# Staging of the repeated sample rows and slot numbers in PSUM at the start of the mixture-of-experts loop

A Trainium2 kernel in raw Bass, reviewed for correctness before it was run.

## The reference

~~~python
import jax, jax.numpy as jnp
from jax import lax
import numpy as np
D_MODEL = 1024
BATCH = 1
SEQ = 256
DEPTH = 1
DEC_BATCH = 8
DEC_SEQ = 1
PAST_LEN = 2048
PAGE_SIZE = 128
D_RNN = D_MODEL
RNN_HEADS = 16
RNN_BLOCK = D_RNN // RNN_HEADS
CONV_W = 4
RG_C = 8.0
SSD_EXPAND = 2
D_INNER = SSD_EXPAND * D_MODEL
SSD_HEAD_DIM = 64
SSD_HEADS = D_INNER // SSD_HEAD_DIM
SSD_GROUPS = 4
HEADS_PER_GROUP = SSD_HEADS // SSD_GROUPS
D_STATE = 128
SSD_CONV_DIM = D_INNER + 2 * SSD_GROUPS * D_STATE
CHUNK = 128
N_EXPERTS = 32
TOP_K = 4
D_EXPERT = D_MODEL
SWIGLU_LIMIT = 7.0
SWIGLU_ALPHA = 1.702
EXPERT_BLOCK = 128
EPS = 1e-6
IN_SPLITS = (D_RNN,
             2 * D_RNN,
             2 * D_RNN + D_INNER,
             2 * D_RNN + D_INNER + SSD_CONV_DIM,
             2 * D_RNN + D_INNER + SSD_CONV_DIM + SSD_HEADS,
             2 * D_RNN + D_INNER + SSD_CONV_DIM + SSD_HEADS + D_MODEL)
N_IN = IN_SPLITS[-1] + D_MODEL
kernel_name = 'hybrid_rglru_ssd_moe_step'
def rmsnorm(x, g):
    xf = x.astype(jnp.float32)
    y = xf * lax.rsqrt(jnp.mean(xf * xf, axis=-1, keepdims=True) + EPS)
    return (y * g.astype(jnp.float32)).astype(x.dtype)
def causal_conv(x, buf, w, b):
    xx = jnp.concatenate([buf.astype(x.dtype), x], axis=1)
    c = x.shape[-1]
    y = lax.conv_general_dilated(xx, w[:, None, :].astype(x.dtype), window_strides=(1,), padding='VALID',
                                 dimension_numbers=('NWC', 'WIO', 'NWC'), feature_group_count=c)
    return y + b.astype(x.dtype), xx[:, -(CONV_W - 1):].astype(buf.dtype)
def rg_lru(x, h0, w_rg, b_rg, w_ig, b_ig, lam):
    bsz, L, _ = x.shape
    xb = x.reshape(bsz, L, RNN_HEADS, RNN_BLOCK)
    r = jax.nn.sigmoid(jnp.einsum('blhi,hij->blhj', xb, w_rg) + b_rg).reshape(bsz, L, D_RNN)
    i = jax.nn.sigmoid(jnp.einsum('blhi,hij->blhj', xb, w_ig) + b_ig).reshape(bsz, L, D_RNN)
    log_a = (-RG_C * r.astype(jnp.float32)) * jax.nn.softplus(-lam.astype(jnp.float32))
    a = jnp.exp(log_a)
    mult = jnp.sqrt(-jnp.expm1(2.0 * log_a))
    bt = mult * (i * x).astype(jnp.float32)
    def combine(lhs, rhs):
        a1, b1 = lhs
        a2, b2 = rhs
        return a1 * a2, a2 * b1 + b2
    a_cum, b_cum = lax.associative_scan(combine, (a, bt), axis=1)
    h = a_cum * h0.astype(jnp.float32)[:, None] + b_cum
    return h.astype(x.dtype), h[:, -1].astype(h0.dtype)
def ssd_chunked(x, dt, A, Bm, Cm, s0):
    b, L = x.shape[:2]
    q = min(CHUNK, L)
    nc = -(-L // q)
    pad = nc * q - L
    padf = lambda t: jnp.pad(t, [(0, 0), (0, pad)] + [(0, 0)] * (t.ndim - 2))
    x, dt, Bm, Cm = padf(x), padf(dt), padf(Bm), padf(Cm)
    x = x.reshape(b, nc, q, SSD_GROUPS, HEADS_PER_GROUP, SSD_HEAD_DIM)
    dt = dt.reshape(b, nc, q, SSD_GROUPS, HEADS_PER_GROUP)
    Bm = Bm.reshape(b, nc, q, SSD_GROUPS, D_STATE)
    Cm = Cm.reshape(b, nc, q, SSD_GROUPS, D_STATE)
    a_cum = jnp.cumsum(dt * A.reshape(SSD_GROUPS, HEADS_PER_GROUP), axis=2)
    xdt = x * dt[..., None]
    ac = jnp.moveaxis(a_cum, 2, -1)
    diff = ac[..., :, None] - ac[..., None, :]
    causal = jnp.tril(jnp.ones((q, q), dtype=bool))
    decay = jnp.exp(jnp.where(causal, diff, -jnp.inf))
    cb = jnp.einsum('bcqgn,bckgn->bcgqk', Cm, Bm)
    y_diag = jnp.einsum('bcgqk,bcghqk,bckghp->bcqghp', cb, decay, xdt)
    a_last = a_cum[:, :, -1]
    decay_st = jnp.exp(a_last[:, :, None] - a_cum)
    states = jnp.einsum('bcqgn,bcqgh,bcqghp->bcghpn', Bm, decay_st, xdt)
    def step(carry, inp):
        st, dec = inp
        return carry * dec[..., None, None] + st, carry
    s_init = s0.reshape(b, SSD_GROUPS, HEADS_PER_GROUP, SSD_HEAD_DIM, D_STATE)
    s_fin, prev = lax.scan(step, s_init, (jnp.moveaxis(states, 1, 0), jnp.moveaxis(jnp.exp(a_last), 1, 0)))
    prev = jnp.moveaxis(prev, 0, 1)
    y_off = jnp.einsum('bcqgn,bcghpn,bcqgh->bcqghp', Cm, prev, jnp.exp(a_cum))
    y = (y_diag + y_off).reshape(b, nc * q, SSD_HEADS, SSD_HEAD_DIM)[:, :L]
    return y, s_fin.reshape(b, SSD_HEADS, SSD_HEAD_DIM, D_STATE)
def mixer(u, lru_conv0, lru_h0, ssd_conv0, ssd_s0, w_in, conv_lru_w, conv_lru_b, w_rg, b_rg, w_ig, b_ig,
          lam, w_proj_a, conv_ssd_w, conv_ssd_b, dt_bias, a_log, d_skip, ssd_norm, w_proj_b, w_out):
    b, L, _ = u.shape
    proj = u @ w_in
    lru_x, lru_gate, z, xbc, dt_raw, g_a, g_b = jnp.split(proj, IN_SPLITS, axis=-1)
    xc, lru_conv1 = causal_conv(lru_x, lru_conv0, conv_lru_w, conv_lru_b)
    h, lru_h1 = rg_lru(xc, lru_h0, w_rg, b_rg, w_ig, b_ig, lam)
    branch_a = (jax.nn.gelu(lru_gate) * h) @ w_proj_a
    xbc_c, ssd_conv1 = causal_conv(xbc, ssd_conv0, conv_ssd_w, conv_ssd_b)
    xbc_c = jax.nn.silu(xbc_c).astype(jnp.float32)
    xs, Bm, Cm = jnp.split(xbc_c, [D_INNER, D_INNER + SSD_GROUPS * D_STATE], axis=-1)
    dt = jax.nn.softplus(dt_raw.astype(jnp.float32) + dt_bias.astype(jnp.float32))
    A = -jnp.exp(a_log.astype(jnp.float32))
    xh = xs.reshape(b, L, SSD_HEADS, SSD_HEAD_DIM)
    y, ssd_s1 = ssd_chunked(xh, dt, A, Bm.reshape(b, L, SSD_GROUPS, D_STATE),
                            Cm.reshape(b, L, SSD_GROUPS, D_STATE), ssd_s0.astype(jnp.float32))
    y = y + d_skip.astype(jnp.float32)[:, None] * xh
    y = y.reshape(b, L, D_INNER) * jax.nn.silu(z.astype(jnp.float32))
    yg = y.reshape(b, L, SSD_GROUPS, D_INNER // SSD_GROUPS)
    yg = yg * lax.rsqrt(jnp.mean(yg * yg, axis=-1, keepdims=True) + EPS)
    y = (yg.reshape(b, L, D_INNER) * ssd_norm.astype(jnp.float32)).astype(u.dtype)
    branch_b = y @ w_proj_b
    merged = jax.nn.sigmoid(g_a) * branch_a + jax.nn.sigmoid(g_b) * branch_b
    return merged @ w_out, (lru_conv1, lru_h1, ssd_conv1, ssd_s1.astype(ssd_s0.dtype))
def moe(u, w_router, b_router, w_gate_up, b_gate_up, w_down, b_down):
    b, L, D = u.shape
    xt = u.reshape(-1, D)
    T = xt.shape[0]
    logits = (xt @ w_router + b_router).astype(jnp.float32)
    top_v, top_i = lax.top_k(logits, TOP_K)
    gates = jax.nn.softmax(top_v, axis=-1)
    n_assign = T * TOP_K
    flat_e = top_i.reshape(-1)
    flat_g = gates.reshape(-1)
    flat_tok = jnp.arange(n_assign, dtype=jnp.int32) // TOP_K
    order = jnp.argsort(flat_e)
    sorted_e = flat_e[order]
    counts = jnp.bincount(flat_e, length=N_EXPERTS)
    padded = (counts + EXPERT_BLOCK - 1) // EXPERT_BLOCK * EXPERT_BLOCK
    pend = jnp.cumsum(padded)
    pstart = pend - padded
    ustart = jnp.cumsum(counts) - counts
    dest = pstart[sorted_e] + jnp.arange(n_assign) - ustart[sorted_e]
    n_blocks = -(-n_assign // EXPERT_BLOCK) + N_EXPERTS
    n_rows = n_blocks * EXPERT_BLOCK
    row_tok = jnp.zeros((n_rows,), jnp.int32).at[dest].set(flat_tok[order])
    row_g = jnp.zeros((n_rows,), jnp.float32).at[dest].set(flat_g[order])
    block_e = jnp.minimum(jnp.searchsorted(pend, jnp.arange(n_blocks) * EXPERT_BLOCK, side='right'),
                          N_EXPERTS - 1)
    xr = xt[row_tok].reshape(n_blocks, EXPERT_BLOCK, D)
    def expert_block(args):
        xb, e = args
        gu = xb @ w_gate_up[e] + b_gate_up[e]
        gate, up = gu[:, :D_EXPERT], gu[:, D_EXPERT:]
        gate = jnp.minimum(gate, SWIGLU_LIMIT)
        up = jnp.clip(up, -SWIGLU_LIMIT, SWIGLU_LIMIT)
        act = (up + 1.0) * (gate * jax.nn.sigmoid(SWIGLU_ALPHA * gate))
        return act @ w_down[e] + b_down[e]
    yr = lax.map(expert_block, (xr, block_e)).reshape(n_rows, D)
    y = jnp.zeros((T, D), jnp.float32).at[row_tok].add(yr.astype(jnp.float32) * row_g[:, None])
    return y.astype(u.dtype).reshape(b, L, D)
def setup_inputs(seed: int = 0) -> dict:
    key = jax.random.key(seed)
    ks = iter(jax.random.split(key, 40))
    f32 = jnp.float32
    nrm = lambda shape, scale: jax.random.normal(next(ks), shape, f32) * scale
    s = jax.random.uniform(next(ks), (DEPTH, D_RNN), f32, 0.9, 0.999) ** (1.0 / RG_C)
    lam = jnp.log(s) - jnp.log1p(-s)
    dt0 = jnp.exp(jax.random.uniform(next(ks), (DEPTH, SSD_HEADS), f32, float(np.log(1e-3)), float(np.log(1e-1))))
    dt_bias = dt0 + jnp.log(-jnp.expm1(-dt0))
    a_log = jnp.log(jax.random.uniform(next(ks), (DEPTH, SSD_HEADS), f32, 1.0, 16.0))
    return {
        'x_prompt': nrm((BATCH, SEQ, D_MODEL), 1.0),
        'x_sample': nrm((DEC_BATCH, DEC_SEQ, D_MODEL), 1.0),
        'state_lru_conv': nrm((DEPTH, DEC_BATCH, CONV_W - 1, D_RNN), 1.0),
        'state_lru_h': nrm((DEPTH, DEC_BATCH, D_RNN), 0.5),
        'state_ssd_conv': nrm((DEPTH, DEC_BATCH, CONV_W - 1, SSD_CONV_DIM), 1.0),
        'state_ssd': nrm((DEPTH, DEC_BATCH, SSD_HEADS, SSD_HEAD_DIM, D_STATE), 0.1),
        'norm_mix': 1.0 + nrm((DEPTH, D_MODEL), 0.02),
        'w_in': nrm((DEPTH, D_MODEL, N_IN), D_MODEL ** -0.5),
        'conv_lru_w': nrm((DEPTH, CONV_W, D_RNN), CONV_W ** -0.5),
        'conv_lru_b': nrm((DEPTH, D_RNN), 0.01),
        'w_rg': nrm((DEPTH, RNN_HEADS, RNN_BLOCK, RNN_BLOCK), RNN_BLOCK ** -0.5),
        'b_rg': nrm((DEPTH, RNN_HEADS, RNN_BLOCK), 0.01),
        'w_ig': nrm((DEPTH, RNN_HEADS, RNN_BLOCK, RNN_BLOCK), RNN_BLOCK ** -0.5),
        'b_ig': nrm((DEPTH, RNN_HEADS, RNN_BLOCK), 0.01),
        'lam': lam,
        'w_proj_a': nrm((DEPTH, D_RNN, D_MODEL), D_RNN ** -0.5),
        'conv_ssd_w': nrm((DEPTH, CONV_W, SSD_CONV_DIM), CONV_W ** -0.5),
        'conv_ssd_b': nrm((DEPTH, SSD_CONV_DIM), 0.01),
        'dt_bias': dt_bias,
        'a_log': a_log,
        'd_skip': 1.0 + nrm((DEPTH, SSD_HEADS), 0.02),
        'ssd_norm': 1.0 + nrm((DEPTH, D_INNER), 0.02),
        'w_proj_b': nrm((DEPTH, D_INNER, D_MODEL), D_INNER ** -0.5),
        'w_out': nrm((DEPTH, D_MODEL, D_MODEL), D_MODEL ** -0.5),
        'norm_ffn': 1.0 + nrm((DEPTH, D_MODEL), 0.02),
        'w_router': nrm((DEPTH, D_MODEL, N_EXPERTS), D_MODEL ** -0.5),
        'b_router': nrm((DEPTH, N_EXPERTS), 0.01),
        'w_gate_up': nrm((DEPTH, N_EXPERTS, D_MODEL, 2 * D_EXPERT), D_MODEL ** -0.5),
        'b_gate_up': nrm((DEPTH, N_EXPERTS, 2 * D_EXPERT), 0.01),
        'w_down': nrm((DEPTH, N_EXPERTS, D_EXPERT, D_MODEL), D_EXPERT ** -0.5),
        'b_down': nrm((DEPTH, N_EXPERTS, D_MODEL), 0.01),
        'norm_final': 1.0 + nrm((D_MODEL,), 0.02),
    }
def reference(x_prompt, x_sample, state_lru_conv, state_lru_h, state_ssd_conv, state_ssd,
              norm_mix, w_in, conv_lru_w, conv_lru_b, w_rg, b_rg, w_ig, b_ig, lam, w_proj_a,
              conv_ssd_w, conv_ssd_b, dt_bias, a_log, d_skip, ssd_norm, w_proj_b, w_out,
              norm_ffn, w_router, b_router, w_gate_up, b_gate_up, w_down, b_down, norm_final):
    bp = x_prompt.shape[0]
    xp, xs = x_prompt, x_sample
    p_lc, p_lh, p_sc, p_ss = [], [], [], []
    s_lc, s_lh, s_sc, s_ss = [], [], [], []
    for l in range(DEPTH):
        mix_p = (w_in[l], conv_lru_w[l], conv_lru_b[l], w_rg[l], b_rg[l], w_ig[l], b_ig[l], lam[l],
                 w_proj_a[l], conv_ssd_w[l], conv_ssd_b[l], dt_bias[l], a_log[l], d_skip[l], ssd_norm[l],
                 w_proj_b[l], w_out[l])
        ffn_p = (w_router[l], b_router[l], w_gate_up[l], b_gate_up[l], w_down[l], b_down[l])
        zero_st = (jnp.zeros((bp, CONV_W - 1, D_RNN), state_lru_conv.dtype),
                   jnp.zeros((bp, D_RNN), state_lru_h.dtype),
                   jnp.zeros((bp, CONV_W - 1, SSD_CONV_DIM), state_ssd_conv.dtype),
                   jnp.zeros((bp, SSD_HEADS, SSD_HEAD_DIM, D_STATE), state_ssd.dtype))
        m, (lc, lh, sc, ss) = mixer(rmsnorm(xp, norm_mix[l]), *zero_st, *mix_p)
        xp = xp + m
        xp = xp + moe(rmsnorm(xp, norm_ffn[l]), *ffn_p)
        p_lc.append(lc); p_lh.append(lh); p_sc.append(sc); p_ss.append(ss)
        m, (lc, lh, sc, ss) = mixer(rmsnorm(xs, norm_mix[l]), state_lru_conv[l], state_lru_h[l],
                                    state_ssd_conv[l], state_ssd[l], *mix_p)
        xs = xs + m
        xs = xs + moe(rmsnorm(xs, norm_ffn[l]), *ffn_p)
        s_lc.append(lc); s_lh.append(lh); s_sc.append(sc); s_ss.append(ss)
    y_prompt = rmsnorm(xp, norm_final)
    y_sample = rmsnorm(xs, norm_final)
    return (y_prompt, y_sample,
            jnp.stack(p_lc), jnp.stack(p_lh), jnp.stack(p_sc), jnp.stack(p_ss),
            jnp.stack(s_lc), jnp.stack(s_lh), jnp.stack(s_sc), jnp.stack(s_ss))
_drawn_inputs = setup_inputs
def setup_inputs(seed=0):
    import zlib
    import numpy as np
    out = dict(_drawn_inputs(seed))
    spreads = {}
    factors = {'b_rg': 26.762, 'b_ig': 7.519, 'b_gate_up': 8.0, 'b_down': 8.0, 'norm_final': 8.352}
    for name, (base, spread) in spreads.items():
        noise = np.random.default_rng([zlib.crc32(name.encode()), seed]).standard_normal(out[name].shape)
        drawn = base * np.exp(spread * noise) if base else spread * noise
        out[name] = __import__('jax').numpy.asarray(drawn.astype(out[name].dtype))
    for name, factor in factors.items():
        out[name] = (out[name] * factor).astype(out[name].dtype)
    return out
~~~

## The kernel before

This version failed with a data race:

~~~text
PsumBankConflict: PSUM bank conflict (core 0): Activation READ(bank7) and the earlier PE WRITE(bank7) both use PSUM bank 7, partitions 0-31, and nothing orders them: the earlier instruction is PE instruction #1302 and engine Activation is only synchronized with PE instructions through #1301. Two engines may not access one 2048-byte PSUM bank within the same 32-partition quadrant at the same time, reads included and whether or not their bytes overlap (here partitions 0-127 on PE and 0-31 on Activation): the bank is one single-ported RAM per partition and the hardware does not arbitrate. On trn2 the NEFF runs to completion and NRT reports TRAINIUM_NC_ERROR_TYPE_PSUM_COLLISION (NRT_EXEC_COMPLETED_WITH_ERR, code 1004), a colliding read can return corrupted data and a colliding Activation or DVE write is mostly dropped; measured for every pairing of a PE write, an Activation read or write and a DVE read or write in one block, clean across quadrants and across banks. Order the two with a semaphore wait, or put them on different banks. (neuron-cc's scheduler fences such pairs, in a pass concourse does not run; Tile serializes the accesses to each PSUM bank.)
Prior Instruction I-3551 :  PE Matmult out=[dt.float32@bank7_set+320:[[512, 128], [1, 32]]] in=[dt.float32@plain_conv_set+17126:[[19008, 8], [1, 32]], dt.float32@repeat_set:[[128, 8], [1, 128]]] start_tensor_calc=True stop_tensor_calc=True tile_size=(32, 128) tile_position=(0, 0) 
[cut]
~~~

Parts that the change does not touch are left out, as marked.

~~~python
from contextlib import ExitStack
import concourse.bass as bass
from concourse import mybir
from concourse.alu_op_type import AluOpType as ALU
ACT = mybir.ActivationFunctionType
F32 = mybir.dt.float32
U32 = mybir.dt.uint32
I32 = mybir.dt.int32
AXX = mybir.AxisListType.X
P = 128
D = 1024
KT = D // P
TP = 256
TS = 8
NT = TP + TS
CHUNK = 128
CW = 4
HIST = CW - 1
CIN = HIST + TP + CW * TS
S_IN = HIST + TP
HEADS, HD, GROUPS, NS = 32, 64, 4, 128
HPG = HEADS // GROUPS
E, TOPK, SLOTS = 32, 4, 64
MAXP = -(-NT // SLOTS)
EPS = 1e-6
NEG = -1e30
XS, BT, CT, LX = 0, 16, 20, 24
NCONV = 32
GATE, Z, GA, GB, NPLAIN = 0, 8, 24, 32, 40
W_COL = [4096, 5120, 6144, 0, 1024, 2048, 3072, 8224, 7200]
DT_COL = 7168
FILL = (0, 1), (2,), (3, 4), (5,), (6, 7), (8, 9, 10), (11,), (12, 13)
FILLED = sum(map(len, FILL))
SLOT = 2048
NSLOT = 12
WIDE = 2 * SLOT
MSLOT = 8
ROUND = 2
QUADS = E // 4
QUAD = 4 * SLOTS
PAIR = 2 * SLOTS
PAIRS = E // 2
CHUNKS = 12
WARM = 14
def build(nc, a):
    with ExitStack() as ctx:
        def sb(name, shape, dt=F32):
            return ctx.enter_context(nc.sbuf_tensor(name, shape, dt))
        def sem(name):
            return ctx.enter_context(nc.semaphore(name))
# ... lines 51 to 66 left out
        hv = sb("hv", [HEADS, 64])
        repeat = sb("repeat", [TS, P])
        plain = plain_t[:, :].rearrange("p (t n) -> p t n", n=NT)
        conv = conv_t[:, :].rearrange("p (t n) -> p t n", n=NT)
# ... lines 71 to 151 left out
        logits, mark = scratch(3, E), scratch(3, E)
        slot_of = scratch(3, E + 2)
        top, top_i, top_f = scratch(3, 8), scratch(3, 8).bitcast(U32), scratch(3, TOPK)
        hot = scratch(3, TOPK, E)
# ... lines 156 to 174 left out
        ROWS = (P, P, TS)
        ac_dram = nc.dram_tensor("ac_dram", [HEADS, TP], F32, kind="Internal").ap()
        x_dram = nc.dram_tensor("x_dram", [HEADS * HD, TS], F32, kind="Internal").ap()
        y_dram = nc.dram_tensor("y_dram", [HEADS * HD, TS], F32, kind="Internal").ap()
        bc_dram = nc.dram_tensor("bc_dram", [TS, 2 * GROUPS * NS], F32, kind="Internal").ap()
        ps = [ctx.enter_context(nc.psum_tensor(f"bank{i}", [P, 512], F32)) for i in range(8)]
# ... lines 181 to 206 left out
        names = """a_ready scale_ready y_half y_half_copied ac_stored acc2_emptied acc_emptied acc_ready bc_stored bias_loaded cdec_exp
# ... lines 208 to 215 left out
            x_var x_diag xs_back xs_out xn_ready xt_filled xt_ready xw_ready y_copied y_final y_step y_stored ys_back ys_out
            ysq_ready ysum_ready ypair_ready spread_set rep_filled rep_taken slots_taken yr_ready yz_ready z_silu""".split()
        S = {name: sem(name) for name in names}
        st_loaded, st_stored = [sem(f"st_loaded{i}") for i in range(4)], [sem(f"st_stored{i}") for i in range(4)]
# ... lines 220 to 228 left out
        p_first = [[ps[3], ps[4]], [ps[5], ps[6]], [ps[2], ps[2]], [ps[3], ps[3]]]
        p_xt, p_y, p_ht, p_pg = ps[0:4], ps[4:6], ps[6], ps[7]
        p_rows = [ps[0:2], ps[2:4], ps[6:8]]
        p_gu = [ps[0:2], ps[2:4]]
# ... lines 233 to 459 left out
        def _(act):
# ... lines 461 to 627 left out
            nc.scalar.activation(rms0[:, 0:1], ones[:, 0:1], ACT.Sqrt)
            take_tiles(74, 77)
            b = take_bank(act, "gn")
            nc.scalar.activation(y_rms, b[0:GROUPS, 0:NT], ACT.Sqrt, bias=eps_col[0:GROUPS, :], scale=4.0 / 2048).then_inc(emptied["s"], 1)
            take_tiles(77, 80)
            act.wait_ge(S["acc_emptied"], 72)
            nc.scalar.activation(plain[:, GA:GA + 16, :], plain[:, GA:GA + 16, :], ACT.Sigmoid).then_inc(S["ga_ready"], 1)
            nc.scalar.activation(rms0[:, 0:1], ones[:, 0:1], ACT.Sqrt)
            act.dma_start(w_router, a["w_router"][0].rearrange("(k p) e -> p k e", p=P)).then_inc(S["router_loaded"], 16)
            act.dma_start(b_router, a["b_router"].to_broadcast([P, E])).then_inc(S["router_loaded"], 16)
            act.wait_ge(S["acc_ready"], 80)
            for n in range(4):
                act.dma_start(e_bias[E * n:E * n + E, :], a["b_gate_up"][0][:, 512 * n:512 * n + 512]).then_inc(S["bias_loaded"], 16)
            act.dma_start(y_out[0:E, :], a["b_down"][0]).then_inc(S["bias_loaded"], 16)
            def square_u(t, h):
                act.wait_ge(S["u_filled"], 3 * h + t + 1)
                nc.scalar.activation(u_junk[t][h][0:ROWS[t], :], p_u[t][h][0:ROWS[t], :], ACT.Square,
                                     accum_out=ssq_h[0:ROWS[t], t, h:h + 1]).then_inc(S["usq_ready"], 1)
            def root_u(t):
                act.wait_ge(S["part_ready"], t + 1)
                act.wait_ge(S["usq_ready"], 4 + t)
                nc.scalar.activation(ssq[0:ROWS[t], t:t + 1], ssq_h[0:ROWS[t], t, 1:2], ACT.Sqrt, bias=ssq_p[0:ROWS[t], t:t + 1],
                                     scale=1.0 / D).then_inc(S["urms_ready"], 1)
            for t in range(3):
                square_u(t, 0)
            for t in range(3):
                square_u(t, 1)
                root_u(t)
            for h in range(2):
                for t, n in enumerate(ROWS):
                    act.wait_ge(S["rstd_ready"], t + 1)
                    nc.scalar.activation(u_tok[0:n, t, 512 * h:512 * h + 512], p_u[t][h][0:n, :], ACT.Copy,
                                         scale=rstd_u[0:n, t:t + 1]).then_inc(S["u_taken"], 1)
            def take_xt(g, u, b, banks, split=False):
                act.wait_ge(S["xt_filled"], 4 * g + b + 1)
                for c in (2 * b, 2 * b + 1):
                    o = 0 if split else QUAD * (c % 2)
                    ins = nc.scalar.activation(xt_at(u, c, QUAD), banks[c % 2][:, o:o + QUAD], ACT.Copy, scale=n_ffn_x[:, c:c + 1])
                ins.then_inc(S["xt_ready"], 1)
            def squash(m):
                act.wait_ge(S["g1_ready"], m + 1)
                nc.scalar.activation(sg, g1, ACT.Sigmoid, scale=1.702).then_inc(S["sg_ready"], 1)
            def take_hidden(m, w):
                act.wait_ge(S["ht_filled"], m + 1)
                nc.scalar.copy(ht[:, w].rearrange("p c s -> p (c s)"), p_ht[:, :]).then_inc(S["ht_ready"], 1)
            def take_gathered(g, u, b):
                take_xt(g, u, b, [p_xt[b % 2]] * 2)
            act.wait_ge(S["nffx_loaded"], 16)
            for b in range(2):
                take_xt(0, 0, b, p_first[b], True)
            act.wait_ge(S["gates_in"], 3)
            for t, n in enumerate(ROWS):
                ins = nc.scalar.activation(gates[0:n, t, :], gates[0:n, t, :], ACT.Exp)
            ins.then_inc(S["gates_exp"], 1)
            act.wait_ge(S["comb_emptied"], 2)
            act.wait_ge(S["bias_loaded"], 80)
            nc.scalar.copy(y_out[:, 0:1], y_out[:, 0:1]).then_inc(S["y_copied"], 1)
            act.wait_ge(S["passes_ready"], 1)
            n_passes = act.value_load(passes[0:1, 0:1], min_val=1, max_val=MAXP)
            def take_pair(p, quad, u, r, final=False, first=False):
                i = PAIRS * p + 2 * quad + r
                g = QUADS * p + quad + 1
                if first:
                    take_xt(g - 1, u, 2, p_first[2])
                    with act.If(p < 1):
                        act.wait_ge(S["pg_filled"], 1)
                        nc.scalar.copy(pgt[0:E, :], p_pg[0:E, 0:NT]).then_inc(S["pgt_ready"], 1)
                    take_xt(g - 1, u, 3, p_first[3])
                    with act.If(p < 1):
                        act.wait_ge(S["rep_filled"], 1)
                        for h in range(2):
                            nc.scalar.copy(u_tok[:, 2, 512 * h:512 * h + 512], p_y[h][:, :]).then_inc(S["rep_taken"], 1)
                squash(2 * i)
                take_hidden(2 * i, 0)
                act.wait_ge(S["pg_filled"], i + 2)
                nc.scalar.copy(pgt, p_pg[:, 0:NT]).then_inc(S["pgt_ready"], 1)
                squash(2 * i + 1)
                if not (final and r):
                    if not final:
                        take_gathered(g, 1 - u, 2 * r)
                    take_hidden(2 * i + 1, 1)
                    if not final:
                        take_gathered(g, 1 - u, 2 * r + 1)
                    act.wait_ge(S["w_used"], CHUNKS * i + CHUNKS)
                    for h in range(2):
                        ins = nc.scalar.copy(y_out[:, 512 * h:512 * h + 512], p_y[h][:, :])
                    ins.then_inc(S["y_copied"], 1)
                    return
                take_hidden(2 * i + 1, 1)
                nc.scalar.activation(rstd_u[:, 0:1], ones[:, 0:1], ACT.Sqrt)
                act.wait_ge(S["y_half"], p + 1)
                nc.scalar.copy(y_out[:, 0:512], p_y[0][:, :]).then_inc(S["y_half_copied"], 1)
            with act.Fori(0, n_passes) as p:
                with act.If(p > 0):
                    for b in range(2):
                        take_xt(QUADS * p, 0, b, p_first[b], True)
                take_pair(p, 0, 0, 0, first=True)
                take_pair(p, 0, 0, 1)
                with act.Fori(0, QUADS // 2 - 1) as q:
                    for u in range(2):
                        for r in range(ROUND):
                            take_pair(p, 2 * q + 1 + u, 1 - u, r)
                for r in range(ROUND):
                    take_pair(p, QUADS - 1, 1, r, True)
            def square_rows(t, h):
                n = ROWS[t]
                act.wait_ge(S["fin_filled"], 6 * n_passes + (3 * h + t))
                nc.scalar.activation(squares[0:n, t, 512 * h:512 * h + 512], p_rows[t][h][0:n, :],
                                     ACT.Square, accum_out=ssq_h[0:n, t, h:h + 1]).then_inc(S["sq_sum"], 1)
            def root_rows(t):
                n = ROWS[t]
                act.wait_ge(S["sum_half"], t + 1)
                act.wait_ge(S["sq_sum"], (3, 4, 6)[t])
                nc.scalar.activation(ssq[0:n, t:t + 1], ssq_h[0:n, t, 1:2], ACT.Sqrt, bias=ssq_p[0:n, t:t + 1],
                                     scale=1.0 / D).then_inc(S["fin_rms"], 1)
            square_rows(0, 0)
            square_rows(1, 0)
            for t in range(2):
                square_rows(t, 1)
                root_rows(t)
            for h in range(2):
                square_rows(2, h)
            root_rows(2)
        @block.tensor
        def _(pe):
            pe.wait_ge(S["ident_set"], 1)
            def turn(out, src, k):
                return nc.tensor.transpose(out, src, ident[0:k, 0:k])
            def keep_clock(n):
                for _ in range(n):
                    mm(ps[1][:, 0:P], ident[:, :], ident[:, :], True, True)
            keep_clock(WARM)
            for s in x_loaded:
                pe.wait_ge(s, 16)
            def turn_x(ks):
                for k in ks:
                    b = open_bank(f"x{k}")
                    for t, n in enumerate(ROWS):
                        ins = turn(b[:, P * t:P * t + n], x_rows[0:n, t, P * k:P * k + P], n)
# ... lines 767 to 938 left out
                return mm(p_logits[:, 0:3 * E], cmask[0:1, :], cmask[0:1, 0:3 * E], start, stop)
            def logits_step(k):
                pe.wait_ge(S["acc2_emptied"], KT + k + 1)
                for t, n in enumerate(ROWS):
                    mm(p_logits[0:n, E * t:E * t + E], xT[:, k, P * t:P * t + n], w_router[:, k, :], False, False)
                if k == KT - 1:
                    add_zeros(False, True).then_inc(S["logits_filled"], 1)
            def turn_u(t, h, js):
                n = ROWS[t]
                for j in js:
                    ins = turn(p_u[t][h][0:n, P * j:P * j + P], xT[:, 4 * h + j, P * t:P * t + n], P)
                if js[-1] == 3:
                    ins.then_inc(S["u_filled"], 1)
            def keep_busy(bank, n):
                for _ in range(n):
                    mm(bank[:, 256:256 + P], ident[:, :], ident[:, :], True, True)
            pe.wait_ge(emptied["s"], sum(w == "s" for _, w in uses))
            pe.wait_ge(emptied["v"], sum(w == "v" for _, w in uses))
            add_zeros(True, False)
            for t in range(KT):
                project(12, KT, lambda k: plain[:, GA + k, :], 16, t, t + 1, ready=lambda k: (S["merged_ready"], k + 1))
                if t == 1:
                    pe.wait_ge(S["wr_scaled"], 1)
                if t:
                    logits_step(t - 1)
                if t == 5:
                    for w in range(3):
                        turn_u(w, 0, range(4))
            turn_u(0, 1, range(3))
            turn_u(1, 1, range(3))
            logits_step(KT - 1)
            turn_u(0, 1, [3])
            turn_u(1, 1, [3])
            turn_u(2, 1, range(4))
            keep_busy(p_rank0, 8)
            pe.wait_ge(S["mark_ready"], 1)
            mm(p_rank0[:, 0:E], before[:, :], mark[:, 0, :], True, True).then_inc(S["rank0_filled"], 1)
            pe.wait_ge(S["bias_loaded"], 80)
            pe.wait_ge(S["comb_emptied"], 2)
            pe.wait_ge(S["u_taken"], 2)
            keep_busy(p_first[0][0], 4)
            pe.wait_ge(S["mark_ready"], 2)
            mm(p_rank12[:, 0:E], ones[:, :], mark[:, 0, :], True, False)
            mm(p_rank12[:, 0:E], before[:, :], mark[:, 1, :], False, True)
            mm(p_rank12[0:TS, E:2 * E], ones[:, 0:TS], mark[:, 0, :], True, False)
            mm(p_rank12[0:TS, E:2 * E], ones[:, 0:TS], mark[:, 1, :], False, False)
            mm(p_rank12[0:TS, E:2 * E], before[0:TS, 0:TS], mark[0:TS, 2, :], False, True).then_inc(S["rank12_filled"], 1)
            pe.wait_ge(S["rank0_taken"], 1)
            mm(p_total[:, 0:E], ones[:, :], mark[:, 0, :], True, False).then_inc(S["fin_filled"], 5)
            mm(p_total[:, 0:E], ones[:, :], mark[:, 1, :], False, False)
            mm(p_total[:, 0:E], ones[0:TS, :], mark[0:TS, 2, :], False, True).then_inc(S["total_filled"], 1)
            u_cols = u_tok.rearrange("p t (k i s) -> p t k s i", i=P, s=2)
            def gather_part(out, c, t, start, stop, row=0):
                rows = slice(row, row + TS) if t == 2 else slice(0, P)
                return mm(out, u_cols[rows, t, c // 2, c % 2, :], pick[rows, t].rearrange("p w s -> p (w s)"), start, stop)
            def gather(out, c):
                for t in range(3):
                    ins = gather_part(out[:, QUAD * (c % 2):QUAD * (c % 2) + QUAD], c, t, t == 0, t == 2)
                if c % 2:
                    ins.then_inc(S["xt_filled"], 1)
            def gather_samples(c0):
                for c in (c0, c0 + 2):
                    gather_part(p_xt[c % 4 // 2][:, QUAD * (c % 2):QUAD * (c % 2) + QUAD], c, 2, True, False, 32 * (c % 4))
            def gather_prompt(c):
                for t in range(2):
                    ins = gather_part(p_xt[c % 4 // 2][:, QUAD * (c % 2):QUAD * (c % 2) + QUAD], c, t, False, t == 1)
                if c % 2:
                    ins.then_inc(S["xt_filled"], 1)
            def repeat_samples():
                mm(p_pg[:, 320:320 + E], repeat[:, :], slot_of[0:TS, 2, 0:E], True, True)
                for h in range(2):
                    ins = mm(p_y[h][:, :], repeat[:, :], u_tok[0:TS, 2, 512 * h:512 * h + 512], True, True)
                ins.then_inc(S["rep_filled"], 1)
            def first_part(c, t):
                ins = gather_part(p_first[c // 2][c % 2][:, 0:QUAD], c, t, t == 0, t == 2)
                if t == 2 and c % 2:
                    ins.then_inc(S["xt_filled"], 1)
            pe.wait_ge(S["u_taken"], 4)
            for t in range(3):
                pe.wait_ge(S["pick0_ready"], t + 1)
                for c in range(4):
                    first_part(c, t)
            pe.wait_ge(S["passes_ready"], 1)
            n_passes = pe.value_load(passes[0:1, 0:1], min_val=1, max_val=MAXP)
            pe.wait_ge(S["u_taken"], 6)
            def turn_hidden(m):
                pe.wait_ge(S["ha_ready"], m + 1)
                cols = ha.rearrange("p (i s) -> p s i", s=4)
                for c in range(4):
                    ins = turn(p_ht[:, P * c:P * c + P], cols[:, c, :], P)
                ins.then_inc(S["ht_filled"], 1)
            def combine(i, c):
                pe.wait_ge(S["comb_emptied"], KT * i + c + 1)
                mm(p_comb[c % 2][:, 0:NT], y_out[:, P * c:P * c + P], pgt, True, True).then_inc(S["comb_filled"], 1)
            def turn_rest(t):
                n = ROWS[t]
                for h in range(2):
                    for c in range(4):
                        mm(p_rows[t][h][0:n, P * c:P * c + P], xT[:, 4 * h + c, P * t:P * t + n], ident[:, :], c == 0, False)
            def add_last(t, h):
                n = ROWS[t]
                mm(p_rows[t][h][0:n, :], pgt[:, P * t:P * t + n], y_out[:, 512 * h:512 * h + 512], False, True).then_inc(S["fin_filled"], 1)
            def pair(p, quad, u, r, final=False, first=False):
                i = PAIRS * p + ROUND * quad + r
                g = QUADS * p + quad
                def chunk(c):
                    n = CHUNKS * r + c
                    rounds = ROUND * CHUNKS // MSLOT
                    extra = 16 if n % MSLOT >= 6 else 0
                    return n % MSLOT, 16 * rounds * g + 16 * (n // MSLOT + 1) + extra
                def arrived(c):
                    slot, landed_by = chunk(c)
                    pe.wait_ge(w_landed[slot], landed_by)
                    return wide[slot]
                def bias(x):
                    for n in range(4):
                        mm(p_gu[x][n // 2][SLOTS * (n % 2):SLOTS * (n % 2) + SLOTS, :],
                           pick_e[E * n:E * n + E, x, :], e_bias[E * n:E * n + E, :], True, False)
                def gate_up(x, kk):
                    w = arrived(4 * x + kk)
                    for k in (2 * kk, 2 * kk + 1):
                        for n in range(4):
                            o = 2 * D * (k % 2) + 512 * n
                            ins = mm(p_gu[x][n // 2][SLOTS * (n % 2):SLOTS * (n % 2) + SLOTS, :],
                                     xt_at(u, k, QUAD)[:, PAIR * r + SLOTS * x:PAIR * r + SLOTS * x + SLOTS],
                                     w[:, o:o + 512], False, k == KT - 1)
                    ins.then_inc(S["w_used"], 1)
                def down(kk):
                    w = [arrived(KT + 2 * kk + x) for x in range(2)]
                    for c in range(4):
                        for h in range(2):
                            for x in range(2):
                                ins = down_part(w[x], x, kk, c, h)
                                if c == 3 and h:
                                    ins.then_inc(S["w_used"], 1)
                def down_part(w, x, kk, c, h):
                    return mm(p_y[h][SLOTS * x:SLOTS * x + SLOTS, :], ht[:, x, c, SLOTS * kk:SLOTS * kk + SLOTS],
                              w[:, D * c + 512 * h:D * c + 512 * h + 512], kk == c == 0, kk == 1 and c == 3)
                def down_last():
# ... lines 1078 to 1102 left out
                for kk in range(4):
# ... lines 1104 to 1109 left out
                    if first and kk == 1:
                        with pe.If(p < 1):
                            pe.wait_ge(S["gates_set"], 3)
                            for t, n in enumerate(ROWS):
                                ins = turn(p_pg[0:E, P * t:P * t + n], gates_e[0:n, t, :], n)
                            ins.then_inc(S["pg_filled"], 1)
                            repeat_samples()
                    if kk == (2 if first else 0):
                        pe.wait_ge(S["y_copied"], i + 1)
                        pe.wait_ge(S["pgt_ready"], i + 1)
                        if first:
                            pe.wait_ge(S["slots_taken"], 1)
                    if not first:
                        combine(i, 2 * kk)
# ... lines 1124 to 1128 left out
                for kk in range(4):
# ... lines 1130 to 1136 left out
                    if kk == 2:
                        pe.wait_ge(S["pg_ready"], i + 1)
                        for t, n in enumerate(ROWS):
                            ins = turn(p_pg[:, P * t:P * t + n], pg[0:n, t].rearrange("p w s -> p (w s)"), n)
                        ins.then_inc(S["pg_filled"], 1)
                pe.wait_ge(S["gu_emptied"], 2 * i + 1)
# ... lines 1143 to 1188 left out
        def _(dve):
            link = linker(dve, dve_step)
            V = nc.vector
# ... lines 1192 to 1391 left out
            ssd(1)
            V.tensor_copy(repeat.rearrange("p (r q) -> p r q", q=TS), ident[0:TS, 0:TS].unsqueeze(1).to_broadcast([TS, P // TS, TS]))
            done("spread_set", V.tensor_copy(row_of, ident[0:GROUPS, 0:GROUPS].unsqueeze(2).to_broadcast([GROUPS, GROUPS, P])))
            for i in range(2, TS):
# ... lines 1396 to 1436 left out
            def pick_tokens(p, quad):
                ins = V.tensor_tensor(pick, slot_no[:, bass.ds(SLOTS * p, SLOTS)].unsqueeze(1).unsqueeze(1).to_broadcast([P, 3, 4, SLOTS]),
                                      slot_of[:, :, bass.ds(4 * quad, 4)].unsqueeze(3).to_broadcast([P, 3, 4, SLOTS]), ALU.is_equal)
                done("pick_ready", ins)
            def pick_experts(j):
# ... lines 1442 to 1445 left out
            done("wr_scaled", V.tensor_tensor(w_router, w_router, n_ffn.unsqueeze(2).to_broadcast([P, KT, E]), ALU.mult))
            V.memset(slot_of, 0.0)
            V.memset(top_i, 0)
            V.memset(gates_e, 0.0)
            V.tensor_tensor(one_of[:, 0:E], ident[:, 0:E], ident[:, E:2 * E], ALU.add)
            V.tensor_tensor(tmp_e, ident[:, 2 * E:3 * E], ident[:, 3 * E:4 * E], ALU.add)
            link(V.memset(one_of[:, E:E + 2], 0.0))
            link(V.tensor_tensor(one_of[:, 0:E], one_of[:, 0:E], tmp_e, ALU.add))
            pick_experts(0)
            V.memset(y_out[E:2 * E, :], 0.0)
            done("comb_emptied", V.memset(y_out[SLOTS:P, :], 0.0))
            done("comb_emptied", V.memset(pgt, 0.0))
            for t in range(KT):
                dve.wait_ge(S["acc_ready"], 88 + t + 1)
                V.tensor_tensor(xT[:, t, :], xT[:, t, :], ps[t % 2][:, 0:NT], ALU.add).then_inc(S["acc2_emptied"], 1)
                if t == KT - 2:
                    for w, n in enumerate(ROWS):
                        dve.wait_ge(S["usq_ready"], w + 1)
                        done("part_ready", V.tensor_scalar(ssq_p[0:n, w:w + 1], ssq_h[0:n, w, 0:1], 1.0 / D, EPS, ALU.mult, ALU.add))
            def token_logits(t):
                n = ROWS[t]
                dve.wait_ge(S["urms_ready"], t + 1)
                done("rstd_ready", V.reciprocal(rstd_u[0:n, t:t + 1], ssq[0:n, t:t + 1]))
                dve.wait_ge(S["rstd_ready"], t + 1)
                link(V.scalar_tensor_tensor(out=logits[0:n, t, :], in0=p_logits[0:n, E * t:E * t + E], scalar=rstd_u[0:n, t:t + 1],
                                            in1=b_router[0:n, :], op0=ALU.mult, op1=ALU.add))
                link(V.max(top[0:n, t, :], logits[0:n, t, :]))
                return V.max_index(top_i[0:n, t, :], top[0:n, t, :], logits[0:n, t, :])
            def mark_tokens(t0, n):
                w = slice(t0, t0 + n)
                link(V.tensor_copy(top_f[:, w, :], top_i[:, w, 0:TOPK]))
                link(V.tensor_tensor(hot[:, w], e_no[:, :].unsqueeze(1).unsqueeze(1).to_broadcast([P, n, TOPK, E]),
                                     top_f[:, w, :].unsqueeze(3).to_broadcast([P, n, TOPK, E]), ALU.is_equal))
                done("mark_ready", V.tensor_reduce(mark[:, w, :], hot[:, w].rearrange("p t k e -> p t e k"), AXX, ALU.add))
            def place_tokens(t, rank):
                n = ROWS[t]
                return V.scalar_tensor_tensor(out=slot_of[0:n, t, 0:E], in0=rank, scalar=1.0, in1=mark[0:n, t, :], op0=ALU.add, op1=ALU.mult)
            def pick_first(t):
                done("pick0_ready", V.tensor_tensor(pick[:, t], slot_no[:, 0:SLOTS].unsqueeze(1).to_broadcast([P, 4, SLOTS]),
                                                    slot_of[:, t, 0:4].unsqueeze(2).to_broadcast([P, 4, SLOTS]), ALU.is_equal))
            dve.wait_ge(S["logits_filled"], 1)
            link(token_logits(0))
            mark_tokens(0, 1)
            token_logits(1)
            link(token_logits(2))
            mark_tokens(1, 2)
            dve.wait_ge(S["mark_ready"], 2)
            dve.wait_ge(S["rank0_filled"], 1)
            done("rank0_taken", place_tokens(0, p_rank0[:, 0:E]))
            dve.wait_ge(S["rank0_taken"], 1)
            pick_first(0)
            dve.wait_ge(S["rank12_filled"], 1)
            place_tokens(1, p_rank12[:, 0:E])
            link(place_tokens(2, p_rank12[0:TS, E:2 * E]))
            pick_first(1)
            pick_first(2)
            dve.wait_ge(S["total_filled"], 1)
            link(V.tensor_reduce(most, p_total[:, 0:E], AXX, ALU.max))
            link(V.tensor_scalar(steps_f, slot_no[:, 0:MAXP * SLOTS:SLOTS], most, None, ALU.is_le))
            link(V.tensor_reduce(passes_f, steps_f, AXX, ALU.add))
            done("passes_ready", V.tensor_copy(passes, passes_f))
            for t, n in enumerate(ROWS):
                done("gates_in", V.tensor_scalar(gates[0:n, t, :], logits[0:n, t, :], top[0:n, t, 0:1], None, ALU.subtract))
            dve.wait_ge(S["gates_exp"], 1)
            for t, n in enumerate(ROWS):
                ins = V.tensor_tensor_reduce(tmp_g[0:n, t, :], gates[0:n, t, :], mark[0:n, t, :], 1.0, 0.0, ALU.mult, ALU.add, gate_sum[0:n, t:t + 1])
            link(ins)
            for t, n in enumerate(ROWS):
                ins = V.reciprocal(gate_sum[0:n, t:t + 1], gate_sum[0:n, t:t + 1])
            link(ins)
            for t, n in enumerate(ROWS):
                done("gates_set", V.tensor_scalar(gates_e[0:n, t, :], tmp_g[0:n, t, :], gate_sum[0:n, t:t + 1], None, ALU.mult))
            dve.wait_ge(S["rep_filled"], 1)
            done("slots_taken", V.tensor_copy(slot_of[:, 2, 0:E], p_pg[:, 320:320 + E]))
            def accumulate(i, c):
                dve.wait_ge(S["comb_filled"], KT * i + c + 1)
                done("comb_emptied", V.tensor_tensor(xT[:, c, :], xT[:, c, :], p_comb[c % 2][:, 0:NT], ALU.add))
            def swiglu(i, x):
                m = 2 * i + x
                dve.wait_ge(S["w_used"], CHUNKS * i + 4 * (x + 1))
                V.tensor_scalar(g1, p_gu[x][0][:, :], 7.0, None, ALU.min).then_inc(S["g1_ready"], 1)
                V.tensor_scalar(u1, p_gu[x][1][:, :], 7.0, -7.0, ALU.min, ALU.max).then_inc(S["gu_emptied"], 1)
                dve.wait_ge(S["gu_emptied"], m + 1)
                V.scalar_tensor_tensor(out=u1, in0=u1, scalar=1.0, in1=g1, op0=ALU.add, op1=ALU.mult).then_inc(S["ug_ready"], 1)
                dve.wait_ge(S["ug_ready"], m + 1)
                dve.wait_ge(S["sg_ready"], m + 1)
                V.tensor_tensor(ha, u1, sg, ALU.mult).then_inc(S["ha_ready"], 1)
            n_passes = dve.value_load(passes[0:1, 0:1], min_val=1, max_val=MAXP)
            with dve.Fori(0, n_passes) as p:
                def work(quad, r, final=False):
                    j = ROUND * quad + r
                    i = PAIRS * p + j
                    if r == 0:
                        dve.wait_ge(S["xt_filled"], 4 * (QUADS * p + quad) + 4)
                        dve.wait_ge(S["slots_taken"], 1)
                        pick_tokens(p + 1 if final else p, 0 if final else quad + 1)
                    dve.wait_ge(S["pg_filled"], i + 1)
                    done("pg_marked", V.tensor_tensor(pg, slot_no[:, bass.ds(SLOTS * p, SLOTS)].unsqueeze(1).unsqueeze(1).to_broadcast([P, 3, 2, SLOTS]),
                                                      slot_of[:, :, bass.ds(2 * j, 2)].unsqueeze(3).to_broadcast([P, 3, 2, SLOTS]), ALU.is_equal))
                    dve.wait_ge(S["pg_marked"], i + 1)
                    done("pg_ready", V.tensor_tensor(pg, pg, gates_e[:, :, bass.ds(2 * j, 2)].unsqueeze(3).to_broadcast([P, 3, 2, SLOTS]), ALU.mult))
                    for c in range(KT):
                        accumulate(i, c)
                    swiglu(i, 0)
                    swiglu(i, 1)
                    pick_experts(0 if final and r else j + 1)
                    if final and r:
                        dve.wait_ge(S["w_used"], CHUNKS * i + CHUNKS)
                        done("y_copied", V.tensor_copy(y_out[:, 512:D], p_y[1][:, :]))
                with dve.Fori(0, QUADS - 1) as q:
                    for r in range(ROUND):
                        work(q, r)
                work(QUADS - 1, 0, True)
                work(QUADS - 1, 1, True)
            def half_sum(t):
                n = ROWS[t]
                dve.wait_ge(S["sq_sum"], (1, 2, 5)[t])
                done("sum_half", V.tensor_scalar(ssq_p[0:n, t:t + 1], ssq_h[0:n, t, 0:1], 1.0 / D, EPS, ALU.mult, ALU.add))
            def scale_rows(t):
                n = ROWS[t]
                dve.wait_ge(S["fin_rms"], t + 1)
                done("scale_ready", V.reciprocal(ssq[0:n, t:t + 1], ssq[0:n, t:t + 1]))
                dve.wait_ge(S["scale_ready"], t + 1)
                for h in range(2):
                    w = slice(512 * h, 512 * h + 512)
                    done("out_ready", V.scalar_tensor_tensor(out=rows_out[0:n, t, w], in0=p_rows[t][h][0:n, :], scalar=ssq[0:n, t:t + 1],
                                                             in1=n_final[0:n, w], op0=ALU.mult, op1=ALU.mult))
            dve.wait_ge(S["final_loaded"], 16)
            half_sum(0)
            half_sum(1)
            scale_rows(0)
            scale_rows(1)
            half_sum(2)
            scale_rows(2)
_INS = ['x_prompt', 'x_sample', 'state_lru_conv', 'state_lru_h', 'state_ssd_conv', 'state_ssd', 'norm_mix', 'w_in',
        'conv_lru_w', 'conv_lru_b', 'w_rg', 'b_rg', 'w_ig', 'b_ig', 'lam', 'w_proj_a', 'conv_ssd_w', 'conv_ssd_b',
        'dt_bias', 'a_log', 'd_skip', 'ssd_norm', 'w_proj_b', 'w_out', 'norm_ffn', 'w_router', 'b_router',
        'w_gate_up', 'b_gate_up', 'w_down', 'b_down', 'norm_final']
_CONV = 3072
_OUTS = [(1, TP, D), (TS, 1, D), (1, 1, HIST, D), (1, 1, D), (1, 1, HIST, _CONV), (1, 1, HEADS, HD, NS),
         (1, TS, HIST, D), (1, TS, D), (1, TS, HIST, _CONV), (1, TS, HEADS, HD, NS)]
def kernel(**inputs):
    import numpy as _np
# ... lines 1589 to 1593 left out
    for name in _INS:
        x = _np.ascontiguousarray(inputs[name])
        arrays[f"in_{name}"] = x
        args[name] = nc.dram_tensor(f"in_{name}", x.shape, _mybir.dt.from_np(x.dtype), kind="ExternalInput").ap()
    for i, shape in enumerate(_OUTS):
        args[f"out_{i}"] = nc.dram_tensor(f"out_{i}", shape, _mybir.dt.float32, kind="ExternalOutput").ap()
# ... lines 1600 to 1603 left out
~~~

## The change

Early in the first expert pass, the kernel copies the eight sample tokens' slot numbers and normalised activations to all 128 partitions, so that later sample gathers can run from different 32-row tiles of the PE array. It does so with matmuls against the 0/1 matrix `repeat`. The slot numbers now pass through the hidden-transpose bank `p_ht`, apart from the transposed gates that Activation reads in `p_pg`. `rep_filled` now rises in two steps: one when the slot numbers are ready for the Vector engine, and one when both halves of the activations are ready for Activation.

~~~diff
--- before.py
+++ after.py
@@ -693,9 +693,9 @@
                         act.wait_ge(S["pg_filled"], 1)
                         nc.scalar.copy(pgt[0:E, :], p_pg[0:E, 0:NT]).then_inc(S["pgt_ready"], 1)
                     take_xt(g - 1, u, 3, p_first[3])
                     with act.If(p < 1):
-                        act.wait_ge(S["rep_filled"], 1)
+                        act.wait_ge(S["rep_filled"], 2)
                         for h in range(2):
                             nc.scalar.copy(u_tok[:, 2, 512 * h:512 * h + 512], p_y[h][:, :]).then_inc(S["rep_taken"], 1)
                 squash(2 * i)
                 take_hidden(2 * i, 0)
@@ -1004,9 +1004,9 @@
                     ins = gather_part(p_xt[c % 4 // 2][:, QUAD * (c % 2):QUAD * (c % 2) + QUAD], c, t, False, t == 1)
                 if c % 2:
                     ins.then_inc(S["xt_filled"], 1)
             def repeat_samples():
-                mm(p_pg[:, 320:320 + E], repeat[:, :], slot_of[0:TS, 2, 0:E], True, True)
+                mm(p_ht[:, 0:E], repeat[:, :], slot_of[0:TS, 2, 0:E], True, True).then_inc(S["rep_filled"], 1)
                 for h in range(2):
                     ins = mm(p_y[h][:, :], repeat[:, :], u_tok[0:TS, 2, 512 * h:512 * h + 512], True, True)
                 ins.then_inc(S["rep_filled"], 1)
             def first_part(c, t):
@@ -1515,9 +1515,9 @@
             link(ins)
             for t, n in enumerate(ROWS):
                 done("gates_set", V.tensor_scalar(gates_e[0:n, t, :], tmp_g[0:n, t, :], gate_sum[0:n, t:t + 1], None, ALU.mult))
             dve.wait_ge(S["rep_filled"], 1)
-            done("slots_taken", V.tensor_copy(slot_of[:, 2, 0:E], p_pg[:, 320:320 + E]))
+            done("slots_taken", V.tensor_copy(slot_of[:, 2, 0:E], p_ht[:, 0:E]))
             def accumulate(i, c):
                 dve.wait_ge(S["comb_filled"], KT * i + c + 1)
                 done("comb_emptied", V.tensor_tensor(xT[:, c, :], xT[:, c, :], p_comb[c % 2][:, 0:NT], ALU.add))
             def swiglu(i, x):
~~~

## The check

The check is the build for the chip, then a run in the instruction-level simulator with its race detector on. The run must end, and the outputs must be finite and agree with the reference within bounds. The ways it can end:

A. it passes
B. a data race: two accesses to the same memory (SBUF, PSUM or DRAM) that nothing orders, a PSUM bank conflict among them
C. a semaphore race: a wait that different increments can meet, or an increment or clear that is not ordered with a wait and can change what the wait sees
D. deadlock or hang: instructions wait on each other for ever, whether the build finds the cycle, the simulator stops, or the run times out
E. NaN or inf turns up in an output or on the way
F. wrong values: finite, but they differ from the reference by more than the check allows
G. a read of memory that was never written or still holds another tile's data, or an access out of bounds
H. the build refuses the kernel: no space, an operand or instruction that the hardware rules do not allow, or a check of the builder such as low-precision accumulation
I. the chip stops the program with an error

## The review, before the run

**The old conflict, bank 7.** Activation's `nc.scalar.copy(pgt[0:E, :], p_pg[0:E, 0:NT])` waits for `pg_filled` 1, which the last gate transpose raises (#1301). The unordered write was the next PE instruction, into `p_pg[:, 320:...]`. It now goes to `p_ht`, `ps[6]`. The next visible PE write of bank 7 is the transpose of `pg` in the second `kk` loop. It follows the PE's `pe.wait_ge(S["pgt_ready"], i + 1)`, so Activation's read is finished.

**Bank 6, before the new write.** `p_first[1][1]` is also `ps[6]`. It holds gathered chunk 3, which Activation reads in `take_xt(0, 0, 1, p_first[1], True)`. That read precedes the Exp that raises `gates_exp`. The Vector engine waits for `gates_exp` before it raises `gates_set` three times, and the PE waits for `gates_set` 3 immediately before the gate transposes and `repeat_samples()`. The chain is complete without the omitted lines. It also covers banks 4 and 5, which `p_y` shares with `p_first`. The Vector engine's rank and total reads precede `gates_set` in its program order. Activation's reads of `p_u` are covered by `u_taken` 6.

**Bank 6, after the new write.** The Vector engine reads `p_ht[:, 0:E]` after `rep_filled` 1, which is attached to the producing matmul. The PE waits for `slots_taken` 1 at `kk == 2` of the first pair. `turn_hidden(0)` cannot start until `ha_ready`, which needs `swiglu`, and that needs four `w_used` increments. The hidden transposes therefore come after this read. Activation next touches the bank after `ht_filled`, also downstream.

**`rep_filled` counts.** There is one increment on the slot matmul and one on the `h == 1` activation matmul, both from the PE in program order. `with pe.If(p < 1)` lets them run once. The Vector engine waits for 1 once, before its loop. Activation waits for 2 under its own `If(p < 1)`. Waiting for 1 there would now be too early, and the change raises it.

**SBUF hazards.** The earlier release lets the Vector engine overwrite `slot_of[:, 2, 0:E]` while the two activation matmuls run. Those read only `repeat` and `u_tok`; the one PE reader of `slot_of` has finished. Activation overwrites `u_tok[:, 2]` after both matmuls and after `take_xt(..., 3, ...)`, whose `xt_filled` 4 covers the first gathers. `pick_tokens` waits for `slots_taken` before it reads the new slots.

**Deadlock.** The PE needs `gates_set`, which needs Exp, which Activation reaches after its first two `take_xt` calls; their chunks were gathered before the loop. The Vector engine then needs only the first repeat matmul. The wait for `slots_taken` lies beyond that matmul in PE order. No cycle appears.

**Shape and values.** K is 8, M is 128 and N is 32; all 128 × 32 words read are written, and `start` is set. `repeat[p, 8r+q]` is the identity, so slot numbers copy unchanged. `take_hidden` reads all 512 columns, which the four 128-column transposes refill.

**Least trusted: the omitted body of `pair`, around `gather_samples`.** The earlier run stopped before reaching it. Samples for c = 0 and c = 1 share `ps[0]`, and each starts with `True`. The Trainium skill's "PSUM — Partial Sum Buffer" page says such a start clears the accumulate bits of the whole bank in the written quadrants. Both prompt parts of c = 0 and c = 2 must therefore precede `gather_samples(1)`; otherwise the sample rows are overwritten. Pairing `(c0, c0 + 2)` across two banks fits that order, but the call lines are not shown. A clock-keeping matmul into bank 6 or 7 among the omitted lines would be the other danger.

Every suspicion in the changed lines closes; what remains lies in unseen code.

A 75%, B 9%, C 2%, D 3%, E 1%, F 7%, G 1%, H 1%, I 1%

Forecast: A.

## The result

The version failed with a data race.

~~~text
PsumBankConflict: PSUM bank conflict (core 0): PE WRITE(bank0) and the earlier PE WRITE(bank0) both use PSUM bank 0, partitions 0-31, and nothing orders them: the earlier instruction is PE instruction #1372 and engine PE is only synchronized with PE instructions through #1340. PSUM collision: two Tensor Engine matmuls from different row tiles (stationary operands at SBUF partitions 0 and 32, tiling mode 32x128) write the same PSUM bank quadrant (partitions 0-127 and 0-127) without ordering. The PE array runs different row tiles of one tiling mode concurrently; on trn2 this is NRT error 1004 (PSUM_COLLISION) at 4 or more fp32 columns per matmul and silently wrong sums at 1-2 columns. Order the two with a semaphore wait, or put them on different banks. (neuron-cc's scheduler fences such pairs, in a pass concourse does not run; Tile serializes the accesses to each PSUM bank.)
Prior Instruction I-3680 :  PE Matmult wait:S[rep_taken]>=2 out=[dt.float32@bank0_set:[[512, 128], [1, 256]]] in=[dt.float32@plain_conv_set+7168:[[19008, 8], [1, 256]], dt.float32@plain_conv_set+14656:[[19008, 8], [2, 128]]] start_tensor_calc=True stop_tensor_calc=False tile_size=(32, 128) tile_position=(0, 0) 
Current Instruction I-3686 :  PE Matmult out=[dt.float32@bank0_set+256:[[512, 128], [1, 256]]] in=[dt.float32@plain_conv_set+615424:[[19008, 8], [1, 256]], dt.float32@plain_conv_set+622913:[[19008, 8], [2, 128]]] start_tensor_calc=True stop_tensor_calc=False tile_size=(32, 128) tile_position=(32, 0) 
~~~

## The repair

A later version passed the same check. Against the failing version:

~~~diff
--- before.py
+++ after.py
@@ -992,19 +992,19 @@
                 rows = slice(row, row + TS) if t == 2 else slice(0, P)
                 return mm(out, u_cols[rows, t, c // 2, c % 2, :], pick[rows, t].rearrange("p w s -> p (w s)"), start, stop)
             def gather(out, c):
                 for t in range(3):
                     ins = gather_part(out[:, QUAD * (c % 2):QUAD * (c % 2) + QUAD], c, t, t == 0, t == 2)
                 if c % 2:
                     ins.then_inc(S["xt_filled"], 1)
             def gather_samples(c0):
                 for c in (c0, c0 + 2):
-                    gather_part(p_xt[c % 4 // 2][:, QUAD * (c % 2):QUAD * (c % 2) + QUAD], c, 2, True, False, 32 * (c % 4))
+                    gather_part(p_xt[c % 4 // 2][:, QUAD * (c % 2):QUAD * (c % 2) + QUAD], c, 2, True, False, 32 * (c % 4 // 2))
             def gather_prompt(c):
                 for t in range(2):
                     ins = gather_part(p_xt[c % 4 // 2][:, QUAD * (c % 2):QUAD * (c % 2) + QUAD], c, t, False, t == 1)
                 if c % 2:
                     ins.then_inc(S["xt_filled"], 1)
             def repeat_samples():
                 mm(p_ht[:, 0:E], repeat[:, :], slot_of[0:TS, 2, 0:E], True, True).then_inc(S["rep_filled"], 1)
                 for h in range(2):
                     ins = mm(p_y[h][:, :], repeat[:, :], u_tok[0:TS, 2, 512 * h:512 * h + 512], True, True)
~~~

## Why

**The fault.** It lies in one line of `gather_samples`, which the change under review did not touch:

`gather_part(p_xt[c % 4 // 2][:, QUAD * (c % 2):...], c, 2, True, False, 32 * (c % 4))`

The bank follows `c % 4 // 2`, but the row tile follows `c % 4`. `QUAD` is 4 × 64 = 256.

| `c % 4` | bank | columns | rows |
|---|---|---|---|
| 0 | `ps[0]` | 0–255 | 0–7 |
| 1 | `ps[0]` | 256–511 | 32–39 |
| 2 | `ps[1]` | 0–255 | 64–71 |
| 3 | `ps[1]` | 256–511 | 96–103 |

Each bank thus receives samples from two different row tiles. The stationary operand has 128 columns, so both outputs cover partitions 0–127 and meet in every quadrant. Disjoint columns do not help.

**How the message comes about.** The earlier instruction writes `bank0_set` from tile position (0, 0); the current one writes `bank0_set+256` from (32, 0). The tensor's row is 19008 elements. The current moving operand starts at 615424 = 32 × 19008 + 7168, the same `pick` column 32 partitions down. The stationary operand starts at 622913 = 32 × 19008 + 14657, one element beyond 14656. That is the same `c // 2` with `c % 2` equal to 1. The pair is therefore an even chunk with `c % 4` of 0 and the odd chunk after it.

No increment is attached to the matmuls in `gather_samples`, and the tool finds PE synchronised with its own instructions only through #1340. The earlier write is #1372. Program order on one engine does not count, because the array runs different row tiles of one tiling mode concurrently.

**What the change under review did.** It moved the slot matmul from `p_pg` to `p_ht` and split `rep_filled`. The reported conflict on bank 7 did not come back. The earlier write in the new message carries `wait:S[rep_taken]>=2`, so Activation's copies, which wait for `rep_filled` 2, had run. `gather_samples` is the same before and after. The hazard was already there. The run before stopped at Activation's conflict with PE #1302, before Activation could raise the `rep_taken` that #1372 waits for.

**The repair.** It is the one line, with `32 * (c % 4)` replaced by `32 * (c % 4 // 2)`. Bank and row tile now follow the same index: in `gather_samples`, `ps[0]` is written from rows 0–7 and `ps[1]` from rows 32–39. Two sample matmuls into one bank use the same row tile, so they cannot run side by side from different ones. The pair `(c0, c0 + 2)` still uses two row tiles, in two banks.

This removes the cause rather than silencing the check: the overlapping tiles are gone. The operands stay right, because `repeat` copies the eight sample rows with period 8 and 32 is a multiple of 8. Rows 32–39 therefore hold the same tokens as rows 64–71 or 96–103. The later version passed with no added wait and no change of bank.

**Not settled.** The calls of `gather_samples` and `gather_prompt` are left out above. The printed text does not say which chunk numbers the pair has, nor what ran between I-3680 and I-3686. Ordering the two with a semaphore wait, as the message also suggests, was not run.

## On a chip

The Trainium skill's "PSUM — Partial Sum Buffer" page records a measurement in which two TensorE writes from different row tiles of one tiling mode into one bank and quadrant raise error 1004 at four or more fp32 columns, and these matmuls write 256 each. Whether these two would actually overlap in time on a chip depends on the omitted instructions between them, and it was not run.

## The review in hindsight

The review put its least trust in the right function and then asked only one question about it. It wrote: "Samples for c = 0 and c = 1 share `ps[0]`, and each starts with `True`", and followed that into the accumulate bits. It ended that question with "Pairing `(c0, c0 + 2)` across two banks fits that order, but the call lines are not shown".

The assumption left unchecked was that two PE writes to one bank need nothing beyond program order. The last argument, `32 * (c % 4)`, was in view, and the stated intent already named "different 32-row tiles of the PE array". Evaluating that argument for c = 0 and c = 1 gives row tiles 0 and 32 in the bank the review had just said they share. The page it cited for the accumulate bits also lists this collision.

The order of calls is left out above, so a wait between the two could not be ruled out from the text. The visible line still justified far more than 9% for B.

Its tracing of the changed lines fits the run: bank 7 did not conflict again, and the `rep_filled` and `rep_taken` handshake let PE go on.

## What to carry to other kernels

When small-K matmuls are spread over row tiles, tabulate bank, output quadrants and row tile for every index, and see that no bank and quadrant is written from two row tiles of one tiling mode without a wait or an explicit drain between. Program order on the PE does not order such writes, and disjoint columns do not separate them. Deriving the row tile from the same index as the bank removed the conflict here without a semaphore. After a fix for one race, review the code beyond the old stopping point as code that the failing run did not reach.
